# A change to a kernel

A Trainium2 kernel in Tile. Each change is traced through the code before it is run; then its result is given, and at the end why.

## The inputs

From the reference program:

~~~python
D_MODEL = 1024
BATCH = 1
SEQ = 512
DEPTH = 1
DEC_BATCH = 1
DEC_SEQ = 64
PAST_LEN = 512
CHUNK = 64
HEAD_DIM = 64
A_HEADS = 8
B_HEADS = 8
IDX_HEADS = 4
IDX_DIM = 64
TOPK_MAX = 256
ROPE_THETA = 500000.0
ROT_DIM = HEAD_DIM // 4
Q_BLOCK = 128
N_GROUPS = 4
EXPERTS_PER_GROUP = 8
N_EXPERTS = N_GROUPS * EXPERTS_PER_GROUP
TOP_K_EXPERTS = 2
D_EXPERT = 256
N_BRANCHES = 2
RMS_EPS = 1e-6
A_WIDTH = A_HEADS * HEAD_DIM
B_WIDTH = B_HEADS * HEAD_DIM
IN_WIDTH = 3 * A_WIDTH + IDX_HEADS * IDX_DIM + IDX_DIM + IDX_HEADS + 3 * B_WIDTH + N_BRANCHES * D_MODEL
kernel_name = 'hybrid_dsa_stickbreak_hmoe_stream_step'
_drawn_inputs = setup_inputs
def setup_inputs(seed: int = 0) -> dict:
    key = jax.random.key(seed)
    ks = jax.random.split(key, 26)
    def nrm(k, shape, scale=1.0):
        return jax.random.normal(k, shape, jnp.float32) * scale
    return {
        'x_prompt': nrm(ks[0], (BATCH, SEQ, D_MODEL)),
        'x_sample': nrm(ks[1], (DEC_BATCH, DEC_SEQ, D_MODEL)),
        'cache_a_k': nrm(ks[2], (DEPTH, DEC_BATCH, PAST_LEN, A_HEADS, HEAD_DIM)),
        'cache_a_v': nrm(ks[3], (DEPTH, DEC_BATCH, PAST_LEN, A_HEADS, HEAD_DIM)),
        'cache_a_kidx': nrm(ks[4], (DEPTH, DEC_BATCH, PAST_LEN, IDX_DIM)),
        'cache_b_k': nrm(ks[5], (DEPTH, DEC_BATCH, PAST_LEN, B_HEADS, HEAD_DIM)),
        'cache_b_v': nrm(ks[6], (DEPTH, DEC_BATCH, PAST_LEN, B_HEADS, HEAD_DIM)),
        'c_prompt': nrm(ks[7], (BATCH, D_MODEL)),
        'c_sample': nrm(ks[8], (DEC_BATCH, D_MODEL)),
        'w_ada': nrm(ks[9], (DEPTH, D_MODEL, 6 * D_MODEL), 0.5 * D_MODEL ** -0.5),
        'b_ada': nrm(ks[10], (DEPTH, 6 * D_MODEL), 0.02),
        'norm1_g': 1.0 + nrm(ks[11], (DEPTH, D_MODEL), 0.02),
        'w_in': nrm(ks[12], (DEPTH, D_MODEL, IN_WIDTH), D_MODEL ** -0.5),
        'qnorm_g': 1.0 + nrm(ks[13], (DEPTH, HEAD_DIM), 0.02),
        'knorm_g': 1.0 + nrm(ks[14], (DEPTH, HEAD_DIM), 0.02),
        'w_up_a': nrm(ks[15], (DEPTH, A_WIDTH, D_MODEL), A_WIDTH ** -0.5),
        'w_up_b': nrm(ks[16], (DEPTH, B_WIDTH, D_MODEL), B_WIDTH ** -0.5),
        'w_out': nrm(ks[17], (DEPTH, D_MODEL, D_MODEL), D_MODEL ** -0.5),
        'norm2_g': 1.0 + nrm(ks[18], (DEPTH, D_MODEL), 0.02),
        'w_rg': nrm(ks[19], (DEPTH, D_MODEL, N_GROUPS), D_MODEL ** -0.5),
        'b_rg': nrm(ks[20], (DEPTH, N_GROUPS), 0.01),
        'w_re': nrm(ks[21], (DEPTH, D_MODEL, N_EXPERTS), D_MODEL ** -0.5),
        'b_re': nrm(ks[22], (DEPTH, N_EXPERTS), 0.01),
        'w_e_gate': nrm(ks[23], (DEPTH, N_EXPERTS, D_MODEL, D_EXPERT), D_MODEL ** -0.5),
        'w_e_up': nrm(ks[24], (DEPTH, N_EXPERTS, D_MODEL, D_EXPERT), D_MODEL ** -0.5),
        'w_e_down': nrm(ks[25], (DEPTH, N_EXPERTS, D_EXPERT, D_MODEL), D_EXPERT ** -0.5),
    }
def setup_inputs(seed=0):
    import zlib
    import numpy as np
    out = dict(_drawn_inputs(seed))
    spreads = {}
    factors = {'cache_a_k': 2.903,
     'cache_a_kidx': 2.841,
     'cache_b_k': 8.0,
     'cache_b_v': 3.18,
     'norm1_g': 2.896,
     'qnorm_g': 8.0,
     'knorm_g': 2.926,
     'norm2_g': 5.411,
     'b_rg': 8.0,
     'b_re': 8.0}
    for name, (base, spread) in spreads.items():
        noise = np.random.default_rng([zlib.crc32(name.encode()), seed]).standard_normal(out[name].shape)
        drawn = base * np.exp(spread * noise) if base else spread * noise
        out[name] = jnp.asarray(drawn.astype(out[name].dtype))
    for name, factor in factors.items():
        out[name] = (out[name] * factor).astype(out[name].dtype)
    return out
~~~

## The kernel

This version passes the check below. Parts that the changes do not touch are left out, as marked.

~~~python
from contextlib import ExitStack
import numpy as np
import concourse.bass as bass
import concourse.tile as tile
from concourse import mybir
from concourse._compat import with_exitstack
F32 = mybir.dt.float32
F32R = mybir.dt.float32r
BF = mybir.dt.bfloat16
I32 = mybir.dt.int32
AF = mybir.ActivationFunctionType
ALU = mybir.AluOpType
# ... lines 13 to 17 left out
DEC = 64
PAST = 512
# ... lines 20 to 22 left out
KD = 8
# ... lines 24 to 40 left out
def body(ctx, tc, I, O):
# ... lines 42 to 47 left out
    work = ctx.enter_context(tc.tile_pool(name="work", bufs=2))
# ... lines 49 to 88 left out
    def ada_rows(p, pl):
        m = pl.tile([128, 512], F32, name="modrow", tag="modrow", bufs=1)
        dve.tensor_copy(m, p)
        return m
# ... lines 93 to 111 left out
    def turn_x(t):
        r = rows(t)
        for half in range(2):
            tp = tp_ps("tpx")
            for kk in range(4):
                k = half * 4 + kk
                pe.transpose(tp[:, kk * 128:kk * 128 + r], xt[t][:r, k * 128:(k + 1) * 128], ident[:r, :r])
# ... lines 119 to 123 left out
    def load_ada(q, kk):
        w = wa0[q, kk] = xp.tile([128, 2, 2, 256], F32, name="wa0", tag="raw", bufs=8)
        for i in range(2):
            sp.dma_start(w[:, i], wada[:, 2 * kk + i, 0:2048].rearrange("p (v n) -> p v n", v=2)[:, :, q * 256:(q + 1) * 256])
    ada = {}
    def ada_part(q, kk):
        if kk == 0:
            ada[q] = av_ps("ada0")
        w, p = wa0[q, kk], ada[q]
        for i in range(2):
            k = 2 * kk + i
# ... lines 135 to 156 left out
    def weight_tiles(n, pool_=None, tags=("whi", "wlo"), bufs=2, kk=KD):
        return [(pool_ or w8).tile([128, kk, n], F32R, name=nm, tag=tag, bufs=bufs)
# ... lines 159 to 163 left out
    def split_weights(src, n):
        raw = load_weights(src, n, None, next(slots_))
        hi, lo = weight_tiles(n, kk=src.shape[0] // 128)
# ... lines 167 to 202 left out
    def stacked_sum(p, n):
        u = work.tile([64, 324], F32, name="vsum", tag="vsum")
        act.copy(u[:, :n], p[64:128, :n])
        dve.tensor_add(u[:, :n], p[0:64, :n], u[:, :n])
        return u[:, :n]
    def stacked(p, n, lhs, hi, lo):
# ... lines 209 to 211 left out
        return stacked_sum(p, n)
    pending = []
    def advance():
        for g in list(pending):
            if next(g, True):
                pending.remove(g)
    def flush():
        while pending:
            advance()
# ... lines 221 to 231 left out
    def steps(g, n=99):
        for _ in range(n):
            if next(g, "end") == "end":
                return
    def project(i, handler, banks=(mm_ps, mm_ps)):
        hi, lo = wts.pop(i)
        conv = conv_proj(i + 1)
        for ti, t in enumerate(order):
# ... lines 240 to 247 left out
            if t < 4:
                pending.append(handler(t, p[:, :256]))
            else:
                pending.append(handler(t, stacked(p, 256, lambda k: hT[:, k, HS:HS + 128], hi, lo)))
            advance()
# ... lines 253 to 255 left out
    def do_rope(dst, src, t, nh, eng=dve):
        r = rows(t)
        tab = rope[:r, t, None, :]
        a = Tp.tile([128, 8, 16], F32, name="ra", tag="ra", bufs=2)
        b = Tp.tile([128, 8, 16], F32, name="rb", tag="rb", bufs=2)
        eng.tensor_tensor(a[:r, :nh], src[:, :, 0:16], tab[:, :, 0:16].to_broadcast([r, nh, 16]), op=ALU.mult)
        turned_ = src[:, :, 0:16].rearrange("p h (i c) -> p h i c", i=2)[:, :, ::-1]
        eng.tensor_tensor(b[:r, :nh].rearrange("p h (i c) -> p h i c", i=2), turned_,
                          tab[:, :, 16:32].rearrange("p o (i c) -> p o i c", i=2).to_broadcast([r, nh, 2, 8]), op=ALU.mult)
        eng.tensor_tensor(dst[:, :, 0:16], a[:r, :nh], b[:r, :nh], op=ALU.add)
    def out_rows(o, t, c0, n):
        if t < 4:
            return O[o + "_p"][t * 128:(t + 1) * 128, c0:c0 + n]
        return O[o + "_s"][:, c0:c0 + n]
    def to_T(src, t, c, dst):
        r = rows(t)
        tp = tp_ps("tpq")
        for j in range(2):
            pe.transpose(tp[:, j * 128:j * 128 + r], src[:r, j * 128:(j + 1) * 128], ident[:r, :r])
        evac(t, dst, tp[:, 0:256].rearrange("p (j c) -> p j c", j=2)[:, :, :r])
    def normed_handler(c, gi, out, dst_p, dst_s):
        def f(t, p):
            r = rows(t)
            if t % 2:
                y = work.tile([128, 4, 64], F32, name="yn", tag="yh", bufs=3)
            else:
                y = Wp.tile([128, 4, 64], F32, name="yn", tag="wb", bufs=3)
            src = p[:r].rearrange("p (h d) -> p h d", h=4)
            sq = Tp.tile([128, 4, 64], F32, name="sqh", tag="sqh", bufs=2)
            act.activation(sq[:r], src, AF.Square)
            dve.tensor_mul(y[:r], src, gq[:r, gi, None, :].to_broadcast([r, 4, 64]))
            ss = small.tile([128, 4], F32, name="ssh", tag="ssh")
            dve.reduce_sum(ss[:r], sq[:r], axis=AX.X)
            rs = rstd_of(ss[:r], 4, 1.0 / 64, "rsh")
            yield
            dve.tensor_mul(y[:r], y[:r], rs[:, :, None].to_broadcast([r, 4, 64]))
            do_rope(y[:r], y[:r], t, 4, pool)
            yf = y.rearrange("p h d -> p (h d)")
            if out:
                sp.dma_start(out_rows(out, t, c * 256, 256), yf[:r])
            yield
            if t < 4:
                to_T(yf, t, c, dst_p[:, 2 * c:2 * c + 2, t * 128:t * 128 + 128])
            else:
                to_T(yf, t, c, dst_s[:, 2 * c:2 * c + 2, 512:576])
        return f
    def plain_handler(c, out, dst_p, dst_s):
        def f(t, p):
            r = rows(t)
            y = work.tile([128, 256], F32, name="yp", tag="yh", bufs=3)
            act.copy(y[:r], p[:r])
            if out:
                sp.dma_start(out_rows(out, t, c * 256, 256), y[:r])
            yield
            if t < 4:
                to_T(y, t, c, dst_p[:, 2 * c:2 * c + 2, t * 128:t * 128 + 128])
            else:
                to_T(y, t, c, dst_s[:, 2 * c:2 * c + 2, 512:576])
        return f
    def v_handler(c, out, dst):
        def f(t, p):
            r = rows(t)
            d = dst[:r, t, c * 256:(c + 1) * 256]
            act.copy(d, p[:r])
            sp.dma_start(out_rows(out, t, c * 256, 256), d)
            yield
        return f
    def v_tile(name):
        return Vp.tile([128, KD * 324], F32, name=name, tag="v", bufs=3)[:, 0:NT * 512]
    def qkv_tiles():
        return (Tp.tile([128, 4, NTOK], F32, name="qT", tag="qT"), Tp.tile([128, 4, SEQ], F32, name="kT", tag="kT"),
                Tp.tile([128, 4, PAST + DEC], F32, name="kS", tag="kS"),
                Tp.tile([128, 4, 512], F32, name="vc", tag="vc"))
    def cache_load(src):
        raw = w8.tile([128, 4, 512], F32, name="craw", tag="wa", bufs=1)
        sp.dma_start(raw, src.rearrange("o b (c p) h d -> p (o b c) (h d)", p=128))
        return raw
    def cache_kT(raw, dst):
        for pr in range(4):
            yield
            tp = tp_ps("tpc")
            for c in range(4):
                pe.transpose(tp[:, c * 128:(c + 1) * 128], raw[:, c, pr * 128:(pr + 1) * 128], ident)
            evac(pr, dst[:, pr, 0:512], tp)
    sel, acc = {0: sel0}, {}
# ... lines 341 to 347 stand in the diff
        do_rope(kk[:r, 0:1], kk[:r, 0:1], t, 1)
        do_rope(q[:r], q[:r], t, 4)
        act.copy(kk[:r, 1], kk[:r, 0])
        if t < 4:
            sp.dma_start(O["aki_p"][t * 128:(t + 1) * 128, :], kk[:, 0])
        else:
            sp.dma_start(O["aki_s"], kk[:64, 0])
        yield
        yield
        tp = tp_ps("tpi")
        pe.transpose(tp[:, 0:r], kk[:r].rearrange("p h d -> p (h d)"), ident[:r, :r])
        act.copy(kiT[:, t * 128:t * 128 + 128] if t < 4 else kiS[:, 512:576], tp[:, 0:r])
        to_T(q.rearrange("p h d -> p (h d)"), t, 0, qiT[:, :, t * 128:t * 128 + r])
    def scores(t):
        r = rows(t)
        nk = (t + 1) * 128 if t < 4 else 576
        for h in range(4):
            yield
            j = h % 2
            q = qiT[64 * j:64 * j + 64, h // 2, t * 128:t * 128 + r]
            rel = Xp.tile([128, 576], F32, name="rel", tag="rel", bufs=2)
            parts = ((0, 512), (512, 576)) if t == 4 else ((0, nk),)
            for a, b in parts:
                s = s_ps("sidx")
                kk = kiT[64 * j:64 * j + 64, a:b] if t < 4 else kiS[64 * j:64 * j + 64, a:b]
                pe.matmul(s[:r, :b - a], q, kk, start=True, stop=True)
                act.activation(rel[:r, a:b], s[:r, :b - a], AF.Relu, scale=0.125)
            if h == 0:
                dve.tensor_scalar(acc[t][:r], rel[:r, :nk], wix[:r, t, 0:1], 0.0, op0=ALU.mult, op1=ALU.add)
            else:
                dve.scalar_tensor_tensor(acc[t][:r], rel[:r, :nk], wix[:r, t, h:h + 1], acc[t][:r],
                                         op0=ALU.mult, op1=ALU.add)
        if t < 4:
            dve.memset(acc[t][0:64, nk - 64:nk], SCORE_OUT)
    def choose():
        for i in range(18):
            for t in (4, 3, 2, 1):
                if i < (16 if t < 4 else 18):
                    r = rows(t)
                    m8 = small.tile([128, 8], F32, name="m8", tag="m8")
                    dve.max(m8[:r], acc[t][:r])
                    dve.match_replace(acc[t][:r], m8[:r], acc[t][:r], SCORE_TAKEN)
                    yield
        for t in (4, 3, 2, 1):
# ... lines 392 to 398 stand in the diff
            sp.dma_start(ada_w[n], wada[:, n % KD, 2048 * (n // KD + 1):2048 * (n // KD + 2)])
    def ada_filler(i, k):
        def f():
            if k == 0:
                ada_p[i] = s_ps("adas")
# ... lines 404 to 426 stand in the diff
        for c in range(n):
            pe.transpose(tp[:, c * 128:(c + 1) * 128], E[:, c * 128:(c + 1) * 128], ident)
        PT = Wp.tile([128, 640], F32, name="PT", tag="PT", bufs=3)
        act.copy(PT[:, :nk], tp[:, :nk])
        return PT
    def transposed_s(E):
        PT = Wp.tile([128, 640], F32, name="PT", tag="PT", bufs=3)
        tp = tp_ps("tpe")
        for c in range(4):
            pe.transpose(tp[:, c * 128:(c + 1) * 128], E[:, c * 128:(c + 1) * 128], ident)
        act.copy(PT[:, :512], tp)
        tp = tp_ps("tpe")
        pe.transpose(tp[:64, :128], E[:, 512:576], ident)
        act.copy(PT[:64, 512:640], tp[:64, :128])
        return PT
    def skewed(items, lags=(0, 2, 3)):
        for i in range(len(items) + lags[-1]):
            advance()
            yield i
            for g, lag in enumerate(lags):
                if 0 <= i - lag < len(items):
                    items[i - lag][g]()
    def out_bank(t):
        return (av_ps if t % 2 else mm_ps)("o")
    def mix_prompt(t, qT, kT, v, oT, probs):
        nk = (t + 1) * 128
        st = {}
        def head(c, j):
            def scores():
                s = s_ps("sa")
                pe.matmul(s[:, :nk], qT[64 * j:64 * j + 64, c, t * 128:(t + 1) * 128],
                          kT[64 * j:64 * j + 64, c, 0:nk], start=True, stop=not probs["mask"])
                if probs["mask"]:
                    pe.matmul(s[:, nk - 128:nk], identb, trib[:, 0:128], start=False, stop=True)
                st["e", c, j] = probs["f"](t, nk, [s], 0)
            def turn():
                st["pt", c, j] = transposed(st["e", c, j], nk)
            def values():
                if j == 0:
                    return
                if c == 0:
                    st["o"] = out_bank(t)
                o = st["o"]
                for kc in range(t + 1):
                    for i in range(2):
                        pe.matmul(o[64 * i:64 * i + 64, c * 128:(c + 1) * 128],
                                  v[:, kc, (2 * c + i) * 64:(2 * c + i + 1) * 64],
                                  st["pt", c, i][:, kc * 128:(kc + 1) * 128], start=(kc == 0), stop=(kc == t))
                if c == 3:
                    dve.tensor_copy(oT[:, :, t * 128:(t + 1) * 128], o.rearrange("p (c q) -> p c q", c=4))
            return scores, turn, values
        return [head(c, j) for c in range(4) for j in range(2)]
    def mix_sample(qT, kS, vc, v, oT, probs):
        st = {}
        def first():
            s2 = s_ps("s2")
            for c in range(4):
                for j in range(2):
                    pe.matmul(s2[64 * j:64 * j + 64, c * 64:(c + 1) * 64], qT[64 * j:64 * j + 64, c, 512:576],
                              kS[64 * j:64 * j + 64, c, 512:576], start=True, stop=not probs["mask"])
                if probs["mask"]:
                    pe.matmul(s2[:, c * 64:(c + 1) * 64], identb, trib[:, 128:192], start=False, stop=True)
            st["pre"] = probs["pre"](s2)
        def pair(c):
            def scores():
                if c == 0:
                    first()
                s = s_ps("ss")
                for j in range(2):
                    pe.matmul(s[64 * j:64 * j + 64, :], qT[64 * j:64 * j + 64, c, 512:576],
                              kS[64 * j:64 * j + 64, c, 0:512], start=True, stop=True)
                st["e", c] = probs["f"](4, 576, [s, st["pre"]], c)
            def turn():
                st["pt", c] = transposed_s(st["e", c])
            def values():
                if c == 0:
                    st["o"] = out_bank(4)
                o, PT = st["o"], st["pt", c]
                for kc in range(5):
                    w = 128 if kc < 4 else 64
                    for j in range(2):
                        h = 2 * c + j
                        lhs = vc[:, kc, h * 64:(h + 1) * 64] if kc < 4 else v[0:64, 4, h * 64:(h + 1) * 64]
                        pe.matmul(o[64 * j:64 * j + 64, c * 64:(c + 1) * 64], lhs,
                                  PT[:w, kc * 128 + 64 * j:kc * 128 + 64 * j + 64], start=(kc == 0), stop=(kc == 4))
                if c == 3:
                    dve.tensor_copy(oT[:, :, 512:576], o[:, 0:256].rearrange("p (c q) -> p c q", c=4))
            return scores, turn, values
        return [pair(c) for c in range(4)]
    def softmax_pre(s2):
        x2 = Wp.tile([128, 2, 256], F32, name="x2", tag="pre", bufs=1)
        dve.tensor_copy(x2[:, 0], s2[:, 0:256])
        return x2
    def softmax_probs(t, nk, s, c):
        X = Wp.tile([128, 577], F32, name="X", tag="wa", bufs=3)
        mn = small.tile([128, 2], F32, name="mn", tag="mn")
        n0 = min(nk, 512)
        dve.tensor_tensor_reduce(X[:, :n0], s[0][:, :n0], sel[t][:, :n0], op0=ALU.add, op1=ALU.min,
                                 scale=-0.125, scalar=3.0e38, accum_out=mn[:, 0:1])
        m = mn[:, 0:1]
        if t == 4:
            dve.tensor_tensor_reduce(X[:, 512:576], s[1][:, 0, c * 64:(c + 1) * 64], sel[t][:, 512:576], op0=ALU.add,
                                     op1=ALU.min, scale=-0.125, scalar=mn[:, 0:1], accum_out=mn[:, 1:2])
            m = mn[:, 1:2]
        sm = small.tile([128, 2], F32, name="sm", tag="sm")
        act.activation(X[:, :nk], X[:, :nk], AF.Exp, bias=m, scale=-1.0, accum_out=sm[:, 0:1])
        dve.reciprocal(sm[:, 1:2], sm[:, 0:1])
        dve.tensor_scalar(X[:, :nk], X[:, :nk], sm[:, 1:2], None, op0=ALU.mult)
        return X
    def stick_pre(s2):
        kb = Wp.tile([128, 2, 256], F32, name="kbp", tag="pre", bufs=1)
        act.activation(kb[:, 0], s2[:, 0:256], AF.Sigmoid, scale=-0.125)
        act.activation(kb[:, 1], s2[:, 0:256], AF.Sigmoid, scale=0.125)
        return kb
    def stick_probs(t, nk, s, c):
        K = Wp.tile([128, 577], F32, name="K", tag="wa", bufs=3)
        B = Wp.tile([128, 576], F32, name="B", tag="wb", bufs=3)
        n0 = min(nk, 512)
        act.activation(K[:, :n0], s[0][:, :n0], AF.Sigmoid, scale=-0.125)
        act.activation(B[:, :n0], s[0][:, :n0], AF.Sigmoid, scale=0.125)
        if t == 4:
            pool.tensor_copy(K[:, 512:576], s[1][:, 0, c * 64:(c + 1) * 64])
            pool.tensor_copy(B[:, 512:576], s[1][:, 1, c * 64:(c + 1) * 64])
        pool.memset(K[:, nk:nk + 1], 1.0)
        dve.tensor_tensor_scan(K[:, nk - 1::-1], K[:, nk - 1::-1], zero1.to_broadcast([128, nk]), initial=1.0,
                               op0=ALU.mult, op1=ALU.add)
        dve.tensor_mul(B[:, :nk], B[:, :nk], K[:, 1:nk + 1])
        return B
    pa = {"mask": False, "f": softmax_probs, "pre": softmax_pre}
    pb = {"mask": True, "f": stick_probs, "pre": stick_pre}
    def o_tile(name):
        return v_tile(name)[:, 0:4 * NTOK].rearrange("p (c q) -> p c q", c=4)
    outs = []
    def mixers():
        nonlocal Tp, Xp, Wp, qiT, kiT, kiS
        T_cm, Tp = open_pool(name="Tp", bufs=1)
        qbT, kbT, kbS, vcb = qkv_tiles()
        for t in range(1, 5):
            nk = (t + 1) * 128 if t < 4 else 576
            sel[t] = Tp.tile([128, nk], BF, name=f"sel{t}")
            acc[t] = Tp.tile([128, nk], F32, name=f"acc{t}")
        X_cm, Xp = open_pool(name="Xp", bufs=1)
        qiT = Xp.tile([128, 2, NTOK], F32, name="qiT")
        kiT = Xp.tile([128, SEQ], F32, name="kiT")
        kiS = Xp.tile([128, PAST + DEC], F32, name="kiS")
        act.copy(kiS[:, 0:512], tpk)
# ... lines 573 to 586 stand in the diff
                    next(caches, None)
        steps(caches)
        steps(ranked)
        X_cm.__exit__(None, None, None)
        W_cm, Wp = open_pool(name="Wp", bufs=2)
        ada_load(0)
        fillers.extend(ada_filler(i, k) for i in range(2) for k in range(KD))
        chosen = choose()
        vb = v_tile("vb").rearrange("p (t c) -> p t c", t=NT)
        for i in range(2, 6):
            h = v_handler(i - 2, "bv", vb) if i < 4 else plain_handler(i - 4, None, qbT, qbT)
            for _ in project(i, h):
                steps(chosen, CH[0])
        obT = o_tile("obT")
        va = v_tile("va").rearrange("p (t c) -> p t c", t=NT)
        items = mix_sample(qbT, kbS, vcb, vb, obT, pb)
        for t in range(3, -1, -1):
            items += mix_prompt(t, qbT, kbT, vb, obT, pb)
        values = (g for i in range(6, 8) for g in project(i, v_handler(i - 6, "av", va)))
        for i in skewed(items, LAGB):
            if i % 4 == 3:
                next(values, None)
            steps(chosen, CH[1])
        steps(values)
        steps(chosen)
        qaT, kaT, kaS, vca = qkv_tiles()
        sp.dma_start(vca, I["cache_a_v"].rearrange("o b (c p) h d -> p (o b c) (h d)", p=128))
        for i in range(8, 12):
            h = normed_handler(i - 8, 1, "ak", kaT, kaS) if i < 10 else normed_handler(i - 10, 0, None, qaT, qaT)
            for n, _ in enumerate(project(i, h, (mm_ps, s_ps))):
                if i == 10 and n == 4:
                    kar = cache_load(I["cache_a_k"])
        oaT = o_tile("oaT")
        steps(cache_kT(kar, kaS))
        items = []
        items += mix_prompt(3, qaT, kaT, va, oaT, pa)
        items += mix_sample(qaT, kaS, vca, va, oaT, pa)
        for t in range(3):
            items += mix_prompt(t, qaT, kaT, va, oaT, pa)
        steps(skewed(items, LAGA))
        conv_ = conv_proj(13)
        steps(conv_)
        W_cm.__exit__(None, None, None)
        T_cm.__exit__(None, None, None)
        outs.extend((obT, oaT))
    Tp = Xp = Wp = qiT = kiT = kiS = None
    FILL = (1, 4)
    CH, LAGB, LAGA = (2, 1), (0, 2, 3), (0, 2, 3)
    with tc.manual_schedule(engines=ENG):
        load_x(0)
        sp.dma_start(ident, I["c_ident"])
        load_x(1)
        sp.dma_start(csil[0:8], I["c_prompt"].rearrange("o (k p) -> (o k) p", p=128))
        sp.dma_start(csil[8:16], I["c_sample"].rearrange("o (k p) -> (o k) p", p=128))
        load_x(2)
        sp.dma_start(prow[0:48], I["b_ada"].rearrange("o (k p) -> (o k) p", p=128))
        sp.dma_start(prow[48:56], I["norm1_g"].rearrange("o (k p) -> (o k) p", p=128))
        sp.dma_start(prow[56:64], I["norm2_g"].rearrange("o (k p) -> (o k) p", p=128))
        load_x(3)
        load_ada(0, 0)
        load_ada(0, 1)
        load_x(4)
        load_ada(0, 2)
        load_ada(0, 3)
        hi, lo = wqk = weight_tiles(324, Vp, ("v", "v", "v"), 3)
        raw = Vp.tile([128, KD, 324], F32, name="raw", tag="v", bufs=3)
        wsrc = I["w_in"][0][:, CQI:CQI + 324].rearrange("(k p) n -> p k n", p=128)
        sp.dma_start(raw[:, 0:4], wsrc[:, 0:4])
        for kk in range(4):
            load_ada(1, kk)
        sp.dma_start(raw[:, 4:8], wsrc[:, 4:8])
        square_x(0)
        scale_x(0)
        square_x(1)
        scale_x(1)
        act.activation(csil, csil, AF.Silu)
        turn_x(0)
        square_x(2)
        tpc = tp_ps("tpc")
        pe.transpose(tpc[:, 0:16], csil, ident[0:16, 0:16])
# ... lines 667 to 680 left out
        for kk in range(2):
            ada_part(0, kk)
        turn_x(4)
        for kk in range(2, 4):
            ada_part(0, kk)
        ada_last(0)
        for q in range(2, 4):
            for kk in range(4):
                load_ada(q, kk)
# ... lines 690 to 699 left out
        for q in range(4):
# ... lines 701 to 707 left out
            for i in range(-1, 10 if q < 3 else 5):
# ... lines 709 to 711 left out
                if q < 3 and i == G0[q]:
                    for kk in range(4):
                        ada_part(q + 1, kk)
# ... lines 715 to 747 left out
    for pc in range(4):
        sg = {}
        for nm, g0 in (("a", 0), ("b", 1024)):
            ghi, glo = gw.pop(0) if gw else split_weights(w_in[:, CG + g0 + pc * 256:CG + g0 + pc * 256 + 256], 256)
            for _ in range(2 if pc == 0 else 1):
# ... lines 753 to 792 left out
    def load_out(pc):
        raw = w8.tile([128, KD, 256], F32, name="raw", tag=("raw", "wa")[pc % 2], bufs=1)
        sp.dma_start(raw, w_out[:, pc * 256:(pc + 1) * 256].rearrange("(k p) n -> p k n", p=128))
        raw_out.append(raw)
    def split_out():
# ... lines 798 to 800 left out
        wo.append((hi, lo))
# ... lines 802 to 822 left out
    trif = work.tile([128, 128], F32, name="trif", tag="yh", bufs=3)
# ... lines 824 to 843 left out
    modr = work.tile([32, 128], F32, name="modr", tag="vsum")
# ... lines 845 to 859 left out
    def router_shift():
# ... lines 861 to 864 left out
        crow = work.tile([2, 36], F32, name="crow", tag="vsum")
# ... lines 866 to 881 left out
    def out_add(t, pc, u):
        r = rows(t)
        cs = slice(pc * 256, (pc + 1) * 256)
        tm = work.tile([128, 256], F32, name="tm", tag="yh", bufs=3)
# ... lines 886 to 949 left out
    def halves(t, cut):
# ... lines 951 to 954 left out
        for eng, a, b in ((dve, 0, cut), (pool, cut, D)):
# ... lines 956 to 958 left out
            parts.append((eng, ps_, hv))
# ... lines 960 to 1091 left out
    def ring_tile(k, n, name):
        parts, tag = ring[turnstile[0] % len(ring)]
        turnstile[0] += 1
        if parts == 2:
            return [E1.tile([128, k // 2, n], F32, name=name, tag=tag, bufs=5 if tag == "wy" else 4) for _ in range(2)]
        w = (w8 if parts else E2).tile([128, k, n], F32, name=name, tag=tag, bufs=2 if tag in ("whi", "wlo") else 1)
        return [w[:, a * k // 2:(a + 1) * k // 2] for a in range(2)]
    def expert_tiles(e, tags=None):
        out, todo = [], []
        for i, (nm, src, k, n) in enumerate((("g", wg_, KD, FE), ("u", wu_, KD, FE), ("d", wd_, 2, D))):
# ... lines 1102 to 1108 left out
            out.append(w)
            for a in range(2):
                todo.append((nm, a, w[a], src[:, a * k // 2:(a + 1) * k // 2]))
        return out, todo
    def load(todo):
        for _, _, w, src in todo:
# ... lines 1115 to 1143 left out
    def gathered_T(base, n, oh=None):
        xTs = [Ep.tile([128, KD, 128], F32, name="xT", tag="xT", bufs=3) for _ in range((n + 127) // 128)]
# ... lines 1146 to 1166 left out
    def expert_parts(xT, c0, w, wp, ws, out, gw=None):
# ... lines 1168 to 1175 left out
        sl = work.tile([128, FE], F32, name="sl", tag="yh", bufs=3)
# ... lines 1177 to 1183 left out
        aT = work.tile([128, 2, CAP], F32, name="aT", tag="vsum")
# ... lines 1185 to 1194 left out
        out.append(ye)
# ... lines 1196 to 1201 left out
    def put_rows(ye, idx_ap, e=None):
# ... lines 1203 to 1209 left out
        puts.append(st)
# ... lines 1211 to 1213 left out
    with tc.manual_schedule(engines=ENG):
# ... lines 1215 to 1237 left out
        chain, slot, both = iter(()), iter(()), ((dve, 0, 640), (pool, 640, D))
# ... lines 1239 to 1321 left out
        chain4, slot, weights = choose(4), slots(3), choice_weights()
# ... lines 1323 to 1325 left out
        for _ in range(9):
# ... lines 1327 to 1344 left out
        xTs = [Ep.tile([128, KD, 128], F32, name="xT", tag="xT", bufs=3) for _ in range(2)]
# ... lines 1346 to 1456 left out
def kernel(**inputs):
# ... lines 1458 to 1460 left out
    arrays, I, O = {}, {}, {}
# ... lines 1462 to 1465 left out
        I[n] = nc.dram_tensor("in_" + n, a.shape, mybir.dt.from_np(a.dtype), kind="ExternalInput").ap()
# ... lines 1467 to 1473 left out
    return (y[None, :SEQ], y[None, SEQ:NTOK]) + tuple(r.results[0]["out_" + n] for n, _ in _OUTS[1:])
~~~

## The check

Each version is built for the chip and then run in the instruction-level simulator with its race detector on. The run must end, and the outputs must be finite and agree with the reference within bounds. A version can fail by a data race, a semaphore race, a deadlock, NaN or inf, wrong values, a read of memory that it has not written, or a refusal by the build. The simulator fills memory that was never written with NaN and refuses most reads of bytes that still belong to an earlier tile. Tile gives a tile its slot at its first write; tiles of one tag take their slots in the order in which the code first writes them, while other ready work may be reordered; a deadlock over slots is found when the kernel is built.

## Change 1, to the kernel above

~~~diff
--- before.py
+++ after.py
@@ -341,7 +341,7 @@
     def qk_handler(t, p):
         r = rows(t)
         q = work.tile([128, 4, 64], F32, name="qk", tag="yh", bufs=3)
-        kk = Tp.tile([128, 2, 64], F32, name="kk", tag="kk", bufs=2)
+        kk = Tp.tile([128, 2, 64], F32, name="kk", tag="kk", bufs=5)
         act.copy(q[:r], p[:r, 0:256].rearrange("p (h d) -> p h d", h=4))
         act.copy(kk[:r, 0:1], p[:r, None, 256:320])
         act.copy(wix[:r, t, :], p[:r, 320:324])
@@ -392,7 +392,7 @@
             r = rows(t)
             for j in range(1 if t < 4 else 2):
                 dve.tensor_scalar(sel[t][64 * j:64 * j + r], acc[t][:r], -2.0e38, NEG, op0=ALU.is_gt, op1=ALU.mult)
-    ada_p, ada_w = {}, {}
+    ada_p, ada_w, ada_b = {}, {}, {}
     def ada_load(n):
         if n < 2 * KD:
             ada_w[n] = w8.tile([128, 2048], F32, name="wa", tag="wa", bufs=1)
@@ -404,23 +404,29 @@
             ada_step(ada_p[i], ada_w.pop(KD * i + k), k)
             ada_load(KD * i + k + 1)
             if k == KD - 1:
-                ada_finish(i, ada_p[i])
+                pending.append(ada_finish(i, ada_p[i]))
+            if k == KD - 3:
+                ada_bias(i)
         return f
-    def ada_finish(i, p):
-        m = ada_rows(p, Wp)
-        br = Wp.tile([128, 512], F32, name="brow", tag="brow", bufs=1)
+    def ada_bias(i):
+        br = ada_b[i] = Wp.tile([128, 512], F32, name="brow", tag="brow", bufs=1)
         for j in range(4):
             sp.dma_start(br[32 * j:32 * j + 32, :],
                          I["b_ada"][:, 2048 * (i + 1) + 512 * j:2048 * (i + 1) + 512 * (j + 1)].to_broadcast([32, 512]))
-        dve.tensor_add(m, m, br)
+    def ada_finish(i, p):
+        m = ada_rows(p, Wp)
+        dve.tensor_add(m, m, ada_b[i])
         if i == 1:
             g2row = Wp.tile([64, 512], F32, name="g2row", tag="brow", bufs=1)
             for j in range(2):
                 sp.dma_start(g2row[32 * j:32 * j + 32, :],
                              I["norm2_g"][:, 512 * j:512 * (j + 1)].to_broadcast([32, 512]))
+            for _ in range(3):
+                yield
             dve.scalar_tensor_tensor(m[0:64], m[0:64], 1.0, g2row, op0=ALU.add, op1=ALU.mult)
         for g in range(2):
             sp.dma_start(mod_d[g, 2 * i:2 * i + 2, :].rearrange("v (b n) -> (v b) n", b=2), m[16 * g::32, :])
+        yield
     def transposed(E, nk):
         tp = tp_ps("tpe")
         n = nk // 128
@@ -573,14 +579,17 @@
         kbr = cache_load(I["cache_b_k"])
         load_proj(1)
         sp.dma_start(vcb, I["cache_b_v"].rearrange("o b (c p) h d -> p (o b c) (h d)", p=128))
+        turns = []
         for t in order:
             p = first_rows[t][:, :324]
             index_part(t, *wqk, (7, KD))
-            pending.append(qk_handler(t, p if t < 4 else stacked_sum(p, 324)))
-            advance()
+            turns.append(qk_handler(t, p if t < 4 else stacked_sum(p, 324)))
+            steps(turns[-1], 2)
         caches, ranked = cache_kT(kbr, kbS), (g for t in (4, 1, 2, 3) for g in scores(t))
         for i in range(2):
             for n, _ in enumerate(project(i, plain_handler(i, "bk", kbT, kbS))):
+                if i == 0:
+                    steps(turns[n])
                 for _ in range(((0, 0, 3, 3, 3), (3, 3, 3, 3, 3))[i][n]):
                     next(ranked, None)
                 if i == 0 and n < 4:
~~~

### Trace

1. Hunks in order.
- Hunk 1: tag "kk" in `Tp` goes from 2 to 5 slots, [128, 2, 64] fp32.
- Hunk 2: adds the dict `ada_b`.
- Hunk 3: the `b_ada` loads move to `ada_bias(i)`, called at k == 5; `ada_finish` becomes a generator on `pending`, with three yields before the `g2row` multiply and one at the end. Touches tags "brow" and "modrow" (bufs=1 each, `Wp`), the PSUM tile `ada_p[i]` from `s_ps`, DRAM `mod_d`.
- Hunk 4: `qk_handler` generators leave `pending` for the list `turns`; the first loop runs `steps(turns[-1], 2)`, the tails run inside `project(0, ...)`. Touches "yh" (bufs=3, `work`), "kk", `tp_ps`, `kiT`, `kiS`, `qiT`.

2. Space. A `kk` slot is 2·64·4 = 512 bytes a partition; three more slots add 1536 bytes. The pool totals are left out, so no sum can be formed.

3. Where `qk_handler` is cut. It has two `yield` lines back to back. `steps(g, 2)` calls `next` twice: the first call traces the copies, both ropes and the `aki` store up to the first yield; the second moves to the second yield and traces nothing. The tail stays untraced: `pe.transpose(tp[:, 0:r], kk[:r]...)` and `to_T(q.rearrange(...), t, 0, qiT[...])`. The tail holds the last reader of `kk` and the last reader of `q`.

4. The passing version, by hand. `order` is left out; five token tiles follow from `rows` t = 0..4 and the five-entry tuples `(0, 0, 3, 3, 3)`. Call the handlers g0..g4. Each trip appends one and `advance()` steps all in list order.
- Trip 0: g0 writes q0.
- Trip 1: g0 to its second yield; g1 writes q1.
- Trip 2: g0 tail reads q0 and kk0; then g2 writes q2 and kk2.
- Trip 3: g1 tail; g3 writes q3, whose slot q0 freed in trip 2.
- Trip 4: g2 tail; g4 writes q4.

A bare `yield` gives None, so `if next(g, True)` removes a generator only at its end. At most two `kk` tiles are live at a write, which agrees with the old `bufs=2`; `q` stays within three.

5. The new version: does `kk` fit? All five heads are traced before any tail, so kk0..kk4 are live together. `bufs=5` holds exactly five; that line closes the question for `kk`.

6. Does `q` fit? `q = work.tile([128, 4, 64], F32, name="qk", tag="yh", bufs=3)` is unchanged.
- Trips 0, 1, 2: `act.copy(q[:r], p[:r, 0:256]...)` takes the three "yh" slots for q0, q1, q2.
- Trip 3: the write of q3 needs a slot. It frees only after the transposes in `to_T` of g0, traced at `steps(turns[0])` inside `project(0)`.
- Trip 4: q4 needs the slot of q1, freed in `steps(turns[1])`.

So five `q` tiles are asked of three slots, with readers later in the code than the fourth write.

7. Could reordering carry q0's readers ahead of the q3 write? Two cases.
- If the traced order is kept on each engine: the Trainium skill, "PSUM — Partial Sum Buffer", states that the ScalarE queue is strict FIFO and that matmuls start and complete in program order. ScalarE stands at the q3 copy. The PE would have to reach the g0 tail. Ahead of q0's transposes on the PE stand the matmuls of `index_part` for trip 4, of `project(0)` at ti = 0, and the `kk` transpose. q0's transposes need a "tpq" tile from `tp_ps`, whose slot count is left out. If the PE gets through, q0 frees and q3 is written; the cycle therefore has to be sought further on.
- If ready work is reordered, the same holds: q0's transposes depend on q0, `ident` and a PSUM slot, none of which stands behind the q3 write.

No deadlock follows yet from q3 alone; the order of first writes on the tag decides.

8. First writes on "yh", in code order. `project` does `pending.append(handler(...))` and `advance()`, and then yields (the yield lines are left out); so at n = 0 `plain_handler` traces `act.copy(y[:r], p[:r])` on "yh" before `steps(turns[0])`. Sequence: q0 q1 q2 q3 q4 y0 [tail g0, to_T y0] y1 [tail g1, to_T y1] y2 ...
- q3 takes the slot of q0, q4 that of q1, y0 that of q2.
- q4 needs the PE to run the g1 tail. y0 needs the PE to run the g2 tail.
- In the PE stream, `to_T(y0)` is traced by the `advance()` of ti = 1, where the first `plain_handler` generator resumes after its yield. That is ahead of `steps(turns[1])` and `steps(turns[2])`.
- With PE order kept: transposes of y0 wait for `act.copy(y0)`; that waits for the slot of q2; q2 frees after the g2 tail's transposes, which stand behind y0's transposes. The cycle closes, whatever the size of `tp_ps`.

9. With free reordering of the PE stream. The tails could pass y0's transposes only if they obtain `tp_ps` tiles. `to_T` for y0 and the tails all call `tp_ps`, and tiles of one tag are first written in code order: tpi0, tpq(q0), tpq(y0), tpi1, tpq(q1), tpc, tpq(y1), tpi2, tpq(q2). tpq(q2) comes after tpq(y0), whose first write needs y0, which needs q2 freed by the writes into tpq(q2). The definition of `tp_ps` is left out; where its name argument leaves one common tag, the cycle stands, and where the name is the tag, "tpq" is still shared by all `to_T` calls, so it stands as well. The `mixers()` call site is left out too, but the finding no longer depends on it.

10. `ranked`. At i = 0, n = 2 `scores(4)` starts and reads `qiT`, `kiS`; `steps(turns[n])` precedes it in the same trip. Whether tile 4 is among `order[0..2]` is in lines left out.

11. "brow", one slot. Code order: br0 (k = 5), read by `dve.tensor_add(m, m, ada_b[0])` at the first `advance()` after k = 7; br1 at i = 1, k = 5, eight fillers after br0; `g2row` is written after `tensor_add` reads br1 in the same generator step. Each reader precedes the next write provided an `advance()` falls between, and `project` calls it every trip. `ada_b[i]` is written on all 128 partitions by the four loads before its read.

12. `ada_p[i]` is now read one `advance()` later, while `ada_p[1] = s_ps("adas")` may already be open; slot counts are left out. `skewed` keeps calling `advance()`, which ends `ada_finish` before `W_cm` closes if the fillers have run by then.

13. Weighing. The "yh" cycle of steps 8 and 9 (y0 waits on q2, q2's reader stands behind y0's reader) holds on every schedule and is a deadlock over slots, found at build. The 1536 bytes of step 2 and the points in steps 10 and 12 are only possible faults. The forecast is a deadlock.

Verdict before the run: it deadlocks (chance of passing: 5 in 100).

### Result

The version deadlocked.

~~~text
DeadlockException: Deadlock detected!
Tile qk_749 (needed by I-751, InstTensorCopy from kernel.py::345) is waiting for a slot of tag 'yh' of pool 'work' (bufs=3); all of that tag's slots are held by qk_689, qk_709, qk_729.
If the tiles on a line above must be live at the same time, raise bufs= for their tag or give some of them another tag.
  line 1479, in kernel: with tile.TileContext(nc) as tc:
~~~

## Trying a fix

Step 6: qk_749 is q4; I-751 at line 345 is `act.copy(q[:r], ...)`; qk_689, qk_709 and qk_729, q1 to q3, fill 'yh' (bufs=3). Five slots hold all five `q` tiles at once: `Xp` has likely slack below `Wp`. Step 10's risk, tile 4's tail after `scores(4)`, is ordered away too.

~~~diff
--- before.py
+++ after.py
@@ -341,5 +341,5 @@
     def qk_handler(t, p):
         r = rows(t)
-        q = work.tile([128, 4, 64], F32, name="qk", tag="yh", bufs=3)
+        q = Xp.tile([128, 4, 64], F32, name="qk", tag="qk", bufs=5)
         kk = Tp.tile([128, 2, 64], F32, name="kk", tag="kk", bufs=5)
         act.copy(q[:r], p[:r, 0:256].rearrange("p (h d) -> p h d", h=4))
@@ -580,15 +580,15 @@
         load_proj(1)
         sp.dma_start(vcb, I["cache_b_v"].rearrange("o b (c p) h d -> p (o b c) (h d)", p=128))
-        turns = []
+        turns = {}
         for t in order:
             p = first_rows[t][:, :324]
             index_part(t, *wqk, (7, KD))
-            turns.append(qk_handler(t, p if t < 4 else stacked_sum(p, 324)))
-            steps(turns[-1], 2)
+            turns[t] = qk_handler(t, p if t < 4 else stacked_sum(p, 324))
+            steps(turns[t], 2)
         caches, ranked = cache_kT(kbr, kbS), (g for t in (4, 1, 2, 3) for g in scores(t))
         for i in range(2):
             for n, _ in enumerate(project(i, plain_handler(i, "bk", kbT, kbS))):
                 if i == 0:
-                    steps(turns[n])
+                    steps(turns[(4, 0, 1, 2, 3)[n]])
                 for _ in range(((0, 0, 3, 3, 3), (3, 3, 3, 3, 3))[i][n]):
                     next(ranked, None)
~~~

Five `q` tiles now meet five slots, and "yh" serves only short-lived tiles there. The slots add 5120 bytes to `Xp`: about 18.7 KB against about 27.6 KB printed for `Wp`, likely at the same base. Tile 4's tail precedes `scores(4)`, and tiles 0 and 1 precede `scores(1)`, whatever `order` holds. Left-out PSUM counts and the filler calls around `ada_finish` remain the risk; a pass is more likely than not. Chance of passing: 76 in 100.

The patched version passed the check.

The run shows that five slots suffice for `q` and that the pools fit; the patched version was not run on a chip. The patch cures the fault for the check and keeps the late tails, at 5120 bytes more in `Xp`. That `Xp` and `Wp` share a base was a guess at left-out lines. So was the need to run tile 4's tail first: `order` is not printed, and no run tested that hunk alone, so it is not proven.

## Why change 1 failed

Tiles of one tag that must be live at the same time must not outnumber its `bufs`; the rule comes from the message's own advice on slots. Before the change `advance()` kept it: each tail was traced two trips after its head and before that trip's write, so at most two `q` tiles were live at a write. The change traces every tail after all five heads, so `q1` to `q3` still had readers to come when `q4` needed a slot. With engine order kept (`tc.manual_schedule`), `q1`'s readers stand on the PE behind the transposes of y0 (step 8), and `act.copy` of y0 stands on ScalarE behind the `q4` copy.

On a chip. The build stops while the instructions are being ordered, so no program exists and nothing reaches a chip.

The trace in hindsight. Step 6 found the tag that is short, and it holds; the order in step 8 closes the cycle.

Step 7 is right in "No deadlock follows yet from q3 alone": the build stopped at the fifth `q` tile. Steps 8 and 9 argue from a state ("q3 takes the slot of q0") that the build did reach; step 13 names the y0 cycle, where the reported block is q4, which waits for the slot of q1. Step 9 leaned on `tp_ps`, whose definition is left out.

The patched version keeps "brow" and `ada_p` unchanged, so the doubt of step 12 raised no failure in the check. It runs tile 4's tail first, so its pass does not settle whether the doubt of step 10 was real.

To carry over. When a change defers the tail of a generator, list every tile the tail still reads and count how many of each tag are live at once against its `bufs`; here `kk` was raised to five and `q` on "yh" was left at three.
